# A change to a kernel

A Trainium2 kernel in Tile for eight cores. Each change is traced through the code before it is run; then its result is given, and at the end why.

## The inputs

From the reference program:

~~~python
D_MODEL = 1024
BATCH = 1
SEQ = 512
DEPTH = 2
HEAD_DIM = 64
ROPE_THETA = 10000.0
RMS_EPS = 1e-6
N_BRANCH = 3
A_HEADS = 6
A_WIDTH = A_HEADS * HEAD_DIM
A_BLOCK = 256
A_TOPK = 3
A_QCHUNK = 32
B_HEADS = 6
B_WIDTH = B_HEADS * HEAD_DIM
B_KV_DIM = HEAD_DIM
B_TOPK = 256
B_IDX_HEADS = 4
B_IDX_DIM = HEAD_DIM
B_QCHUNK = 128
C_GROUPS = ((128, 1), (512, 4), (2048, 16))
C_SLOTS = 4
C_HEADS = C_SLOTS * len(C_GROUPS)
C_WIDTH = C_SLOTS * HEAD_DIM
C_BLOCK = 128
IN_SPLITS = (A_WIDTH, A_WIDTH, A_WIDTH, A_WIDTH,
             B_WIDTH, B_KV_DIM, B_KV_DIM, B_WIDTH, B_IDX_HEADS * B_IDX_DIM, B_IDX_DIM, B_IDX_HEADS,
             C_HEADS * HEAD_DIM, C_HEADS * HEAD_DIM, C_HEADS * HEAD_DIM, C_WIDTH,
             N_BRANCH * D_MODEL)
IN_WIDTH = sum(IN_SPLITS)
IN_OFFSETS = tuple(int(o) for o in np.cumsum(IN_SPLITS)[:-1])
kernel_name = 'hybrid_moba_dsa_dilated_gated'
_drawn_inputs = setup_float32
def setup_float32(seed: int = 0) -> dict:
    key = jax.random.key(0)
    ks = jax.random.split(key, 8)
    x = jax.random.normal(ks[0], (BATCH, SEQ, D_MODEL), jnp.float32)
    norm_g = 1.0 + 0.02 * jax.random.normal(ks[1], (DEPTH, D_MODEL), jnp.float32)
    w_in = jax.random.normal(ks[2], (DEPTH, D_MODEL, IN_WIDTH), jnp.float32) * D_MODEL ** -0.5
    w_br_a = jax.random.normal(ks[3], (DEPTH, A_WIDTH, D_MODEL), jnp.float32) * A_WIDTH ** -0.5
    w_br_b = jax.random.normal(ks[4], (DEPTH, B_WIDTH, D_MODEL), jnp.float32) * B_WIDTH ** -0.5
    w_br_c = jax.random.normal(ks[5], (DEPTH, C_WIDTH, D_MODEL), jnp.float32) * C_WIDTH ** -0.5
    w_out = jax.random.normal(ks[6], (DEPTH, D_MODEL, D_MODEL), jnp.float32) * D_MODEL ** -0.5
    final_norm_g = 1.0 + 0.02 * jax.random.normal(ks[7], (D_MODEL,), jnp.float32)
    return {'x': x, 'norm_g': norm_g, 'w_in': w_in, 'w_br_a': w_br_a, 'w_br_b': w_br_b,
            'w_br_c': w_br_c, 'w_out': w_out, 'final_norm_g': final_norm_g}
def setup_float32(seed=0):
    import zlib
    import numpy as np
    out = dict(_drawn_inputs(seed))
    spreads = {}
    factors = {'norm_g': 5.536, 'final_norm_g': 2.867}
    for name, (base, spread) in spreads.items():
        noise = np.random.default_rng([zlib.crc32(name.encode()), seed]).standard_normal(out[name].shape)
        drawn = base * np.exp(spread * noise) if base else spread * noise
        out[name] = jnp.asarray(drawn.astype(out[name].dtype))
    for name, factor in factors.items():
        out[name] = (out[name] * factor).astype(out[name].dtype)
    return out
def setup_inputs():
    return {k: jnp.asarray(v).astype(jnp.bfloat16) for k, v in setup_float32(0).items()}
~~~

## The kernel

This version passes the check below. Parts that the changes do not touch are left out, as marked.

~~~python
import ml_dtypes
import numpy as np
import concourse.bass as bass
from concourse import mybir
from concourse.kernels.custom_comms.mesh import tile_mesh_einops_device
BF = mybir.dt.bfloat16
F = mybir.dt.float32
H = mybir.dt.float16
ACT = mybir.ActivationFunctionType
OP = mybir.AluOpType
AX = mybir.AxisListType
GROUPS = [list(range(8))]
BIG = -1e30
SENT = -3e38
def input_shard_spec():
    return {}
def _tables():
    t = np.arange(512)
    inv = 1.0 / (10000.0 ** (np.arange(0, 64, 2, dtype=np.float32) / np.float32(64)))
    ang = t.astype(np.float32)[:, None] * inv.astype(np.float32)[None, :]
    cos, sin = np.cos(ang).astype(np.float32), np.sin(ang).astype(np.float32)
    r = np.arange(128)
# ... lines 23 to 48 left out
def kernel(tc, ins, outs):
# ... lines 50 to 57 left out
    def bc(ap, axis, shape):
        return ap.unsqueeze(axis).to_broadcast(shape)
    with (
# ... lines 61 to 65 left out
        tc.tile_pool(name="dram", bufs=1, space=bass.MemoryType.DRAM) as dp,
    ):
        def ps(shape, dt=F, tag="ps"):
            return pp.tile(shape, dt, name=tag, tag=tag, bufs={"ps": 3, "pB": 3, "po": 1, "pg": 1}[tag])
        def big(name, dt=F, shape=(128, 512), bufs=None):
            if dt == F:
                return wk.tile([128, 512] if len(shape) == 2 else list(shape), dt, name=name, tag="w2", bufs=8)
            return wk.tile(list(shape), dt, name=name, tag=name, bufs=bufs)
        def act(name, shape, dt=F, bufs=1):
            return ap_.tile(list(shape), dt, name=name, tag=name, bufs=bufs)
        def wview(l):
            return w_in[l].rearrange("(c p) n -> p c n", p=128)
        def ld(l, dst, off, n):
            st = 8 if n < 128 else 4 if n <= 256 else 3
            for k in range(0, 8, st):
                e = min(8, k + st)
                nc.sync.dma_start(out=dst[:, k:e], in_=wview(l)[:, k:e, bass.ds(off, n)])
        def load_o(l, dep=None):
            wk_ = wp.tile([128, 8, 2, 64], BF, name="wkv", tag="wkv")
            wi = wp.tile([128, 8, 68], BF, name="wi", tag="wi")
            wd = wp.tile([128, 8, 2, 128], BF, name="wd", tag="wd")
            wiq = wp.tile([128, 8, 256], BF, name="wiq", tag="wiq")
            wbq = wp.tile([128, 8, 384], BF, name="wbq", tag="wbq")
            W[l].update(kv=wk_, i=wi, d=wd, iq=wiq, bq=wbq)
            if dep is not None:
                for t_ in (wi, wk_[:, :, 0:2, :].rearrange("p c a n -> p c (a n)"), wiq):
                    hold(t_[0:1, :, 0], dep.to_broadcast([1, 8]))
            ld(l, wi[:], 2688, 68)
            ld(l, wk_[:, :, 0:2, :].rearrange("p c a n -> p c (a n)"), 1920, 128)
            ld(l, wiq[:], 2432, 256)
            if l == 0:
                for j in range(4):
                    nc.sync.dma_start(out=xt[:, j, :], in_=x[0, 128 * j:128 * j + 128, :])
        def dup_keys(l, which=(0, 1)):
            eng = nc.gpsimd if l else nc.vector
            for a in which:
                src = W[l]["kv"][:, :, 0, :] if a else W[l]["i"][:, :, 0:64]
                for hf in range(2):
                    eng.tensor_copy(out=W[l]["d"][:, :, a, 64 * hf:64 * hf + 64], in_=src)
        def load_q(l, dep):
            wbq = W[l]["bq"]
            hold(wbq[0:1, :, 0], dep.to_broadcast([1, 8]))
            ld(l, wbq[:], 1536, 384)
            if l == 0:
                for t_, n_ in ((cosn, "cosn"), (sinn, "sinn")):
                    hold(t_[0:1, 0:1], dep)
                    nc.sync.dma_start(out=t_[:], in_=tb[n_][:])
        def hold(tile, dep):
            nc.gpsimd.tensor_copy(out=tile, in_=dep)
        def load_a(l, dep=None):
            wa = wp.tile([128, 8, 3, 128], BF, name="wa", tag="wa")
            W[l]["a"] = wa
            if dep is not None:
                hold(wa[0:1, :, :, 0], bc(dep, 2, [1, 8, 3]))
            for i, o in enumerate((256, 640, 1024)):
                ld(l, wa[:, :, i, :], o, 128)
        def load_s(l, dep=None):
            wsl = wp.tile([128, 8, 4, 64], BF, name="ws", tag="ws")
            W[l]["s"] = wsl
            if dep is not None:
                hold(wsl[0:1, 0, :, 0], dep.to_broadcast([1, 4]))
            ld(l, wsl[:, :, 0, :], pid * 64 + c4 * 2500, 64)
            ld(l, wsl[:, :, 1, :], pid * 64 + 3012, 64)
            ld(l, wsl[:, :, 2, :], pid * 64 + 384 + c4 * 2884, 64)
            ld(l, wsl[:, :, 3, :], pid * 64 + 3780, 64)
        def load_v(l, dep=None):
            wsv = wp.tile([128, 8, 2, 64], BF, name="wsv", tag="wsv")
            W[l]["sv"] = wsv
            if dep is not None:
                hold(wsv[0:1, 0, :, 0], dep.to_broadcast([1, 2]))
            ld(l, wsv[:, :, 0, :], pid * 64 + 768 + c4 * 3268, 64)
            ld(l, wsv[:, :, 1, :], pid * 64 + 4548, 64)
        def load_g(l, dep=None):
            wg = wp.tile([128, 8, 4, 128], BF, name="wg", tag="wg")
            W[l]["g"] = wg
            if dep is not None:
                hold(wg[0:1, :, :, 0], bc(dep, 2, [1, 8, 4]))
            ld(l, wg[:, :, 3, :], pid * 128 + 1152 + d3 * 512 + d6 * 2116, 128)
            for b in range(3):
                ld(l, wg[:, :, b, :], pid * 128 + 5316 + 1024 * b, 128)
        def load_b(l, dep=None):
            wb = wp.tile([128, 8, 1024], BF, name="wb", tag="wb")
            W[l]["b"] = wb
            if dep is not None:
                hold(wb[0:1, :, 0], dep.to_broadcast([1, 8]))
            for k0, k1, nm in ((0, 3, "w_br_a"), (6, 8, "w_br_c"), (3, 6, "w_br_b")):
                v = ins[nm][l].rearrange("(c p) n -> p c n", p=128)
                for k in range(k0, k1):
                    nc.sync.dma_start(out=wb[:, k, :], in_=v[:, k - k0, :])
        def load_t(l, dep=None):
            wt = wp.tile([128, 8, 1024], BF, name="wt", tag="wt")
            W[l]["t"] = wt
            if dep is not None:
                hold(wt[0:1, :, 0], dep.to_broadcast([1, 8]))
            v = ins["w_out"][l].rearrange("(c p) n -> p c n", p=128)
            for k in range(8):
                nc.sync.dma_start(out=wt[:, k, :], in_=v[:, k, :])
        W = [{}, {}]
        eps = cst.tile([128, 1], F, name="eps")
        nc.vector.memset(eps[:], 1e-6)
        dum = cst.tile([128, 1], F, name="dum")
        nc.scalar.activation(out=dum[:], in_=eps[:], func=ACT.Sqrt)
        gin = cst.tile([24, 128], BF, name="gin")
# ... lines 169 to 171 left out
        mats = cst.tile([128, 3, 128], F, name="mats")
# ... lines 173 to 176 left out
        csown = cst.tile([128, 2, 64], F, name="csown")
        nc.scalar.dma_start(out=csown[:], in_=tb["csown"][bass.ds(pid, 1)].rearrange("o p a c -> (o p) a c"))
        b8 = lambda shape, dt=F: ap_.tile(list(shape), dt, name="b8", tag="b8", bufs=4)
        xt = b8([128, 4, 1024], BF)
        load_o(0)
        cb = cst.tile([128, 512], BF, name="cb")
        nc.scalar.dma_start(out=cb[:], in_=tb["cb"][bass.ds(pid, 1)].rearrange("o p c -> (o p) c"))
        cosn = cst.tile([128, 512], F, name="cosn")
        sinn = cst.tile([128, 512], F, name="sinn")
        m0 = cst.tile([128, 4, 512], BF, name="m0")
        m1 = cst.tile([128, 128], BF, name="m1")
        nc.sync.dma_start(out=m1[:], in_=tb["m1"][bass.ds(c4, 1)].rearrange("o p c -> (o p) c"))
        ones = cst.tile([128, 128], F, name="ones")
        nc.vector.memset(ones[:], 1.0)
        identb = cst.tile([128, 128], BF, name="identb")
        nc.vector.tensor_copy(out=identb[:], in_=ident)
        identh = cst.tile([128, 128], H, name="identh")
        nc.vector.tensor_copy(out=identh[:], in_=ident)
        permh = cst.tile([128, 128], H, name="permh")
# ... lines 196 to 198 left out
        gT = cst.tile([128, 3, 8], F, name="gT")
        nc.vector.tensor_copy(out=gT[:], in_=gp[:].rearrange("p (l c) -> p l c", l=3))
        def rstd_of(ss, n, name):
            sd = act(name + "s", [n, ss.shape[1]])
            nc.scalar.activation(out=sd[:], in_=ss, func=ACT.Sqrt, scale=1.0 / 1024, bias=eps[0:n, :])
            rs = act(name + "r", [n, ss.shape[1]])
            nc.vector.reciprocal(out=rs[:], in_=sd[:])
            return rs
        def split(t_, name, n=8):
            a_ = act(name + "h", [128, n, 64], BF)
            nc.scalar.copy(out=a_[:], in_=t_)
            b_ = act(name + "l", [128, n, 64], BF)
            nc.vector.tensor_tensor(out=b_[:], in0=t_, in1=a_[:], op=OP.subtract)
            return [a_, b_]
# ... lines 213 to 215 left out
        ET = mybir.EngineType
# ... lines 217 to 219 left out
        junk = wk.tile([128, 1024], BF, name="junk", tag="w2", bufs=8)
# ... lines 221 to 232 left out
        def seq_stats():
            ss = act("ss", [128, 4])
            for j in range(4):
                junk = wk.tile([128, 1024], BF, name="junk", tag="w2", bufs=8)
                nc.scalar.activation(out=junk[:], in_=xt[:, j, :], func=ACT.Square, accum_out=ss[:, j:j + 1])
            rs = rstd_of(ss[:], 128, "rs")
            nc.scalar.activation(out=dum[:], in_=rs[:, 0:1], func=ACT.Exp, scale=0.0)
            rq = big("rq")
            for j in range(4):
                nc.gpsimd.tensor_scalar(out=rq[:, 128 * j:128 * j + 128], in0=ones[:], scalar1=rs[:, j:j + 1], scalar2=None, op0=OP.mult)
            return rq
        def seq_rows(rq):
            pr_ = ps([128, 512])
            for j in range(4):
                mm(pr_[:, 128 * j:128 * j + 128], rq[:, 128 * j:128 * j + 128], ident, start=(j == 0), stop=(j == 3))
            nc.scalar.copy(out=rsb[:], in_=pr_[:])
            nc.gpsimd.tensor_tensor(out=cosS[:], in0=cosn[:], in1=rsb[:], op=OP.mult)
            nc.gpsimd.tensor_tensor(out=sinS[:], in0=sinn[:], in1=rsb[:], op=OP.mult)
        cso0 = act("cso0", [128, 2, 64])
        def own_scale():
            rep_ = act("repo", [64, 128])
            nc.vector.tensor_scalar(out=rep_[:], in0=ones[0:64, :], scalar1=rso[:], scalar2=None, op0=OP.mult)
            prr = ps([128, 64])
            mm(prr[:], rep_[:], ident[0:64, 0:64], start=True, stop=True)
            nc.vector.tensor_tensor(out=cso0[:], in0=csown[:], in1=bc(prr[:], 1, [128, 2, 64]), op=OP.mult)
        hh, hl = b8([128, 8, 512], BF), b8([128, 8, 512], BF)
        def xprep(k0, k1, step=lambda: None):
            for kc in range(k0, k1):
                p_ = ps([128, 4, 128], BF, tag="pB")
                for j in range(4):
                    nc.tensor.transpose(p_[:, j, :], xt[:, j, 128 * kc:128 * kc + 128], identb[:])
                pf = p_[:].rearrange("p j t -> p (j t)")
                nc.scalar.activation(out=hh[:, kc, :], in_=pf, func=ACT.Copy, scale=gT[:, 0, kc:kc + 1])
                nc.vector.scalar_tensor_tensor(out=hl[:, kc, :], in0=pf, scalar=gT[:, 0, kc:kc + 1], in1=hh[:, kc, :], op0=OP.mult, op1=OP.subtract)
                step()
        hr = hb = norm_a = norm_b = norm_c = None
        for l in range(2):
            w = W[l]
            two = l == 0
            DT = BF if two else H
            XD = F if two else H
            if l:
                man = tc.manual_schedule(engines={ET.PE, ET.Activation, ET.DVE, ET.Pool})
            QO = act("QO", [128, 4, 64])
            QB = act("QB", [128, 5, 64], XD)
# ... lines 278 to 280 left out
            def topk():
                for it in range(16):
                    m8 = top[:, 8 * it:8 * it + 8]
                    nc.vector.max(m8, swh[:])
                    yield
                    if it < 15:
                        nc.vector.match_replace(out=swh[:], in_to_replace=m8, in_values=swh[:], imm_value=SENT)
                        yield
            gen = topk()
            def tk(n=1):
                for _ in range(n):
                    next(gen, None)
            def own_mm(tiles, hq):
                n = len(tiles)
                pq = ps([128, n, 64])
                for i, lhs in enumerate(tiles):
                    for kc in range(8):
                        for s, h_ in enumerate(hq):
                            mm(pq[:, i, :], lhs(kc), h_[:, kc, :], start=(kc == 0 and s == 0), stop=(kc == 7 and s == len(hq) - 1))
                qr = big("qr")
                qrv = qr[:, 0:64 * n].rearrange("p (n c) -> p n c", c=64)
                nc.scalar.copy(out=qrv, in_=pq[:])
                return qrv, n
            def own_rope(qn, dst, cs=None, n_tk=0):
                cso = cs or csown
                qrv, n = qn
                pr_ = ps([128, n, 64])
                mm(pr_[:], perm, qrv, start=True, stop=True)
                t1 = big("t1")
                t1v = t1[:, 0:64 * n].rearrange("p (n c) -> p n c", c=64)
                nc.vector.tensor_tensor(out=t1v, in0=qrv, in1=bc(cso[:, 0, :], 1, [128, n, 64]), op=OP.mult)
                tk(n_tk)
                t2 = big("t2")
                t2v = t2[:, 0:64 * n].rearrange("p (n c) -> p n c", c=64)
                nc.vector.tensor_tensor(out=t2v, in0=pr_[:], in1=bc(cso[:, 1, :], 1, [128, n, 64]), op=OP.mult)
                tk(n_tk)
                for d, a, b in dst:
                    nc.vector.tensor_tensor(out=d, in0=t1v[:, a:b, :], in1=t2v[:, a:b, :], op=OP.add)
# ... lines 319 to 323 left out
            def ag(dst, src):
                tile_mesh_einops_device(tc, dst, src, repeat="R p c -> S p R c", replica_groups=GROUPS)
            def warm(n):
                pw = ps([128, 512], tag="pg")
                for i in range(n):
                    mm(pw[:], identb[:], ho[0][:].rearrange("p c t -> p (c t)"), start=(i == 0), stop=(i == n - 1))
# ... lines 330 to 340 left out
            def iq_rope(a):
                iqn, iwc = a
                own_rope(iqn, [(QO[:, 0:2, :], 0, 2)])
                selw = act("selw", [128, 2, 128])
                for pr in range(2):
                    nc.vector.tensor_scalar(out=selw[:, pr, :], in0=sel, scalar1=iwc[:, pr:pr + 1], scalar2=None, op0=OP.mult)
                return selw
# ... lines 348 to 350 left out
            def own_v():
                pv = ps([64, 192])
                for sl, wv_ in ((slice(0, 64), lambda kc: w["kv"][:, kc, 1, :]), (slice(64, 192), lambda kc: w["a"][:, kc, 2, :])):
                    for kc in range(8):
                        for s, h_ in enumerate(hB):
                            mm(pv[:, sl], h_[:, kc, :], wv_(kc), start=(kc == 0 and s == 0), stop=(kc == 7 and s == ns - 1))
                vo = act("vo", [64, ns, 192], DT)
                if two:
                    vof = act("vof", [64, 192])
                    nc.scalar.mul(out=vof[:], in_=pv[:], mul=rso[:])
                    nc.scalar.copy(out=vo[:, 0, :], in_=vof[:])
                    nc.vector.tensor_tensor(out=vo[:, 1, :], in0=vof[:], in1=vo[:, 0, :], op=OP.subtract)
                else:
                    nc.scalar.copy(out=vo[:, 0, :], in_=pv[:])
                return vo
            def v_x(vo):
                vdr = dp.tile([512, 192 * ns], DT, name=f"vdr{l}")
                tile_mesh_einops_device(tc, vdr[:], vo[:].rearrange("p a f -> p (a f)"), repeat="R p f -> S (R p) f", replica_groups=GROUPS)
                for j in range(4):
                    nc.sync.dma_start(out=vloc[:, j, :], in_=vdr[:].rearrange("(r j q) f -> j r q f", r=8, j=4)[j])
            BQ = [lambda kc, h=h: w["bq"][:, kc, 128 * h:128 * h + 128] for h in range(3)]
            A2 = [lambda kc: w["a"][:, kc, 1, :], lambda kc: w["a"][:, kc, 0, :]]
            A2D = [(ka[:].unsqueeze(1), 0, 1), (QB[:, 3:4, :], 1, 2)]
            BQD = [(QB[:, 0:3, :], 0, 3)]
            if two:
# ... lines 376 to 381 left out
                dep = k2[0:1, 0, 0:1]
                load_s(0, dep)
                load_q(0, dep)
                load_v(0, dep)
                load_a(0, dep)
                nc.sync.dma_start(out=m0[:], in_=tb["m0"][bass.ds(c4, 1)].rearrange("o p j c -> (o p) j c"))
# ... lines 388 to 427 left out
            def merge_a():
                lt = ps([128, 2, 64])
                nc.tensor.transpose(lt[:].rearrange("p a c -> p (a c)"), top[:], ident)
                ls = act("ls", [128, 2, 64])
                nc.vector.tensor_copy(out=ls[:, 0, :], in_=lt[:, 1, :])
                nc.vector.tensor_copy(out=ls[:, 1, :], in_=lt[:, 0, :])
                return ls
            def merge_b(ls):
                lt = ps([128, 128])
                nc.tensor.transpose(lt[:], ls[:].rearrange("p a c -> p (a c)"), ident)
                return lt
            def merge_c(lt):
                tm = big("tm")
                nc.vector.scalar_tensor_tensor(out=tm[:, 0:128], in0=top[:], scalar=-1e29, in1=lt[:, ::-1], op0=OP.max, op1=OP.max)
                thr = act("thr", [128, 1])
                nc.vector.tensor_reduce(out=thr[:], in_=tm[:, 0:128], op=OP.min, axis=AX.X)
                bsel = act("bsel", [128, 512], BF)
                nc.vector.tensor_scalar(out=bsel[:], in0=swd[:], scalar1=thr[:], scalar2=BIG, op0=OP.is_lt, op1=OP.mult)
                return bsel
            def dense(p_, lhs, mv, k0=0, k1=8):
                for kc in range(k0, k1):
                    for s, h in enumerate(hs):
                        mm(p_[:], lhs(kc), mv(h, kc), start=(kc == 0 and s == 0), stop=(kc == 7 and s == ns - 1))
            gs = b8([128, 4, 512], XD)
            gr = b8([128, 8, 4, 64], XD)
            def gx(b):
                tile_mesh_einops_device(tc, gr[:, :, b, :], gs[:, b, :], rearrange="R p (S t) -> S p R t", replica_groups=GROUPS)
            def gates():
                for b in (3, 0, 2, 1):
                    g = ps([128, 512], tag="pg")
                    for k0 in (0, 2, 4, 6):
                        dense(g, wgl(b), rt, k0, k0 + 2)
                        if k0 == 6:
                            if two:
                                gsc = big("gsc")
                                nc.vector.tensor_tensor(out=gsc[:].rearrange("p (r j q) -> p r j q", r=8, j=4), in0=g[:].rearrange("p (r j q) -> p r j q", r=8, j=4), in1=rsb[:].rearrange("p (j r q) -> p r j q", j=4, r=8), op=OP.mult)
                                g = gsc
                            nc.scalar.activation(out=gs[:, b, :], in_=g[:], func=ACT.Tanh, scale=0.5)
                            if b == 3 and not two:
                                raw = big("graw")
                                nc.scalar.copy(out=raw[:], in_=g[:])
                                tmp = big("gtmp")
                                nc.gpsimd.tensor_tensor(out=tmp[:], in0=raw[:], in1=gs[:, 3, :], op=OP.mult)
                                nc.gpsimd.tensor_tensor(out=gs[:, 3, :], in0=tmp[:], in1=raw[:], op=OP.add)
                            elif b == 3:
                                nc.vector.scalar_tensor_tensor(out=gs[:, 3, :], in0=gs[:, 3, :], scalar=1.0, in1=g[:], op0=OP.add, op1=OP.mult)
                            gx(b)
                        yield
            ggen = gates()
            def fl(n):
                for _ in range(n):
                    next(ggen, None)
            def soft_max(src, n, bias, mx):
                sm = big("sm")
                nc.vector.tensor_tensor_reduce(out=sm[:, 0:n], in0=src, in1=bias, scale=1.0, scalar=-3e38, op0=OP.add, op1=OP.max, accum_out=mx)
                tk()
                nm = act("nm", [128, 1], F, bufs=6)
                nc.vector.tensor_scalar(out=nm[:], in0=mx, scalar1=-0.125, scalar2=None, op0=OP.mult)
                return sm, nm
            def soft_exp(sn, n, den, P):
                nc.scalar.activation(out=P, in_=sn[0][:, 0:n], func=ACT.Exp, bias=sn[1][:], scale=0.125, accum_out=den)
            pay0 = act("pay0", [128, 4, 66])
            pay1 = act("pay1", [128, 4, 66])
            def s0_score(qi, p_=None):
                n = 128 * (qi + 1)
                if p_ is None:
                    p_ = ps([128, 512])
                mm(p_[:, 0:n], qk[0][0:64, 128 * qi:128 * qi + 128], qk[1][0:64, 0:n], start=True, stop=True)
                return p_
            def s0_soft(qi, p_):
                n = 128 * (qi + 1)
                sn = soft_max(p_[:, 0:n], n, m0[:, qi, 0:n], pay0[:, qi, 65:66])
                P = wk.tile([128, n], H, name="P0", tag=f"P0_{qi}", bufs=1)
                soft_exp(sn, n, pay0[:, qi, 64:65], P[:, 0:n])
                return P
            def pt_of(P, n):
                pT = ps([128, 4, 128], H)
                for kb in range(n):
                    nc.tensor.transpose(pT[:, kb, :], P[:, 128 * kb:128 * kb + 128], identh[:])
                PT = big("PT", H, (128, 4, 128), bufs=3)
                nc.scalar.copy(out=PT[:, 0:n, :], in_=pT[:, 0:n, :])
                return PT
            def s0_pv(qi, PT):
                for kb in range(qi + 1):
                    for s, v in enumerate(vs):
                        mm(po0[:, qi, :], PT[:, kb, :], v[:, 0, kb, :], start=(kb == 0 and s == 0), stop=(kb == qi and s == ns - 1))
            def loc_score(i, tag="ps"):
                p_ = ps([128, 512], tag="pB" if i else tag)
                qi, kk = (i - 1, kgb) if i else (3, kga[:])
                for hf in range(2):
                    lo = 64 * hf
                    mm(p_[lo:lo + 64, :], QB[lo:lo + 64, qi, :], knat(kk, lo, lo + 64), start=True, stop=True)
                return p_
            def loc_max(i, p_):
                mx = act("mx", [128, 1], F, bufs=4)
                return soft_max(p_[:], 512, (bsel if i else cb)[:], mx[:])
            def loc_exp(sn):
                den = act("den", [128, 1], F, bufs=4)
                P = wk.tile([128, 512], H, name="P", tag="P", bufs=2)
                soft_exp(sn, 512, den[:], P[:])
                return P, den
            def loc_norm(P, den):
                rden = act("rden", [128, 1], F, bufs=4)
                nc.vector.reciprocal(out=rden[:], in_=den[:])
                Pn = big("Pn", H, bufs=2)
                nc.vector.tensor_scalar(out=Pn[:], in0=P[:], scalar1=rden[:], scalar2=None, op0=OP.mult)
                return Pn
            def loc_pv(i, PT):
                for hf in range(2):
                    vc = 0 if i else 64 + 64 * hf
                    for kb in range(4):
                        for s in range(ns):
                            mm(yl[64 * hf:64 * hf + 64, i, :], vl[:, kb, s, vc:vc + 64], PT[:, kb, 64 * hf:64 * hf + 64], start=(kb == 0 and s == 0), stop=(kb == 3 and s == ns - 1))
            y2 = act("y2", [128, 8, 64], XD)
            def gate_y(dst, src):
                nc.vector.scalar_tensor_tensor(out=y2[:, dst[0]:dst[1], :], in0=src, scalar=0.5, in1=gr[:, dst[0]:dst[1], 3, :], op0=OP.mult, op1=OP.mult)
            def splity(lo, hi, name):
                v = y2[:, lo:hi, :]
                return [v] if not two else [t[:] for t in split(v, name, hi - lo)]
            def branch(b, ks, ysrc):
                z = ps([128, 8, 64], tag="pB")
                for m in range(8):
                    for i, (k, o) in enumerate(ks):
                        for s, y_ in enumerate(ysrc):
                            mm(z[:, m, :], w["b"][:, k, 128 * m:128 * m + 128], y_[:, o, :], start=(i == 0 and s == 0), stop=(i == len(ks) - 1 and s == ns - 1))
                return z
            def gated(b, z, lo=0, hi=8):
                u = big("u", shape=(128, 8, 64))
                nc.vector.scalar_tensor_tensor(out=u[:, lo:hi, :], in0=gr[:, lo:hi, b, :], scalar=1.0, in1=z[:, lo:hi, :], op0=OP.add, op1=OP.mult)
                return u
            pis = []
            for pr in range(2):
                pi = ps([128, 512], tag="ps" if two else "pB")
                for hf in range(2):
                    lo = 64 * hf
                    mm(pi[lo:lo + 64, :], QO[lo:lo + 64, pr, :], knat(kgi, lo, lo + 64), start=True, stop=True)
                pis.append(pi)
            wr = [big("wr"), big("wr")]
            nc.vector.tensor_scalar(out=wr[0][:], in0=pis[0][:], scalar1=0.0, scalar2=None, op0=OP.max)
            nc.scalar.activation(out=wr[1][:], in_=pis[1][:], func=ACT.Relu)
            pq0 = ps([128, 512], tag="pg")
            if two:
                xprep(3, 5)
            else:
                bqn = own_mm(BQ, hB)
            psc = ps([128, 512])
            for hf in range(2):
                for pr in range(2):
                    mm(psc[:, 256 * hf:256 * hf + 256], selw[:, pr, :], wr[pr][:, 256 * hf:256 * hf + 256], start=(pr == 0), stop=(pr == 1))
            for hf in range(2):
                lo = 64 * hf
                nc.vector.tensor_tensor(out=swh[lo:lo + 64, :], in0=psc[lo:lo + 64, 256 * hf:256 * hf + 256], in1=cb[lo:lo + 64, 256 * hf:256 * hf + 256], op=OP.add)
            tk()
            nc.vector.tensor_tensor(out=swd[:], in0=psc[:], in1=cb[:], op=OP.add)
            tk()
            if two:
                xprep(5, 8, tk)
                qr = [wk.tile([128, 512], XD, name="qrs", tag="qrs", bufs=2) for _ in range(2)]
                rq = seq_stats()
                tk(2)
                dense(pq0, wsl(0), nat)
                nc.scalar.copy(out=qr[0][:], in_=pq0[:])
                pq1 = ps([128, 512], tag="pB")
                dense(pq1, wsl(1), nat)
                nc.scalar.copy(out=qr[1][:], in_=pq1[:])
                bqn = own_mm(BQ, hB)
                seq_rows(rq)
                tk(10)
                own_rope(bqn, BQD, cso0, 1)
                a2n = own_mm(A2, hB)
                tk(3)
                vo = own_v()
                tk(1)
                own_rope(a2n, A2D, cso0, 1)
                v_x(vo)
                ag(kga[:], ka[:])
                load_b(0, kga[0:1, 0, 0:1])
            else:
                vo = own_v()
                own_rope(a2n, A2D, None, 1)
                ag(kga[:], ka[:])
                v_x(vo)
                load_t(1, ka[0:1, 0:1])
                own_rope(bqn, BQD, None, 1)
                tk(2)
            if not two:
                dense(pq0, wsl(0), nat)
                qr = [wk.tile([128, 512], XD, name="qrs", tag="qrs", bufs=2) for _ in range(2)]
                nc.scalar.copy(out=qr[0][:], in_=pq0[:])
            t1 = [big("t1")]
            nc.gpsimd.tensor_tensor(out=t1[0][:], in0=qr[0][:], in1=cs_[:], op=OP.mult)
            pmat = perm if two else permh[:]
            qk = [act(f"qk{i}", [128, 512], XD) for i in range(2)]
            def rope_q():
                pr0 = ps([128, 512])
                mm(pr0[:], pmat, qr[0][:], start=True, stop=True)
                t2 = big("t2")
                if not two:
                    prs = big("prs")
                    nc.scalar.copy(out=prs[:], in_=pr0[:])
                    nc.gpsimd.tensor_tensor(out=t2[:], in0=prs[:], in1=sn_[:], op=OP.mult)
                    nc.gpsimd.tensor_tensor(out=pi4(qk[0]), in0=resv(t1[0]), in1=resv(t2), op=OP.add)
                    nc.gpsimd.tensor_tensor(out=qk[0][0:64, :], in0=t1[0][0:64, :], in1=t2[0:64, :], op=OP.add)
                    return
                nc.vector.tensor_tensor(out=t2[:], in0=pr0[:], in1=sn_[:], op=OP.mult)
                nc.vector.tensor_tensor(out=pi4(qk[0]), in0=resv(t1[0]), in1=resv(t2), op=OP.add)
                nc.gpsimd.tensor_tensor(out=qk[0][0:64, :], in0=t1[0][0:64, :], in1=t2[0:64, :], op=OP.add)
            def rope_k():
                pr1 = ps([128, 512])
                mm(pr1[:], pmat, qr[1][:], start=True, stop=True)
                t2 = big("t2")
                nc.vector.tensor_tensor(out=t2[:], in0=pr1[:], in1=sn_[:], op=OP.mult)
                tk()
                nc.vector.tensor_tensor(out=qk[1][:], in0=t1[1][:], in1=t2[:], op=OP.add)
            def k_dense():
                pq1 = ps([128, 512], tag="pg")
                dense(pq1, wsl(1), nat)
                nc.scalar.copy(out=qr[1][:], in_=pq1[:])
                t1.append(big("t1"))
                nc.gpsimd.tensor_tensor(out=t1[1][:], in0=qr[1][:], in1=cs_[:], op=OP.mult)
            vf = act("vf", [128, 512], XD)
            pvs = []
            def v_dense(k0=0, k1=8):
                if k0 == 0:
                    pvs.append(ps([128, 512], tag="pg"))
                dense(pvs[0], wsl(2), nat, k0, k1)
                if k1 == 8 and two:
                    nc.vector.tensor_tensor(out=vf[:], in0=pvs[0][:], in1=rsb[:], op=OP.mult)
                elif k1 == 8:
                    nc.scalar.copy(out=vf[:], in_=pvs[0][:])
            idn = ident if two else identh[:]
            vs = [act("vs0", [128, 2, 4, 64], DT)]
            if two:
                vs.append(act("vs1", [128, 2, 4, 64], BF))
            def v_trans():
                for sl in (1, 0):
                    pvt = ps([128, 4, 64], XD)
                    for j in range(4):
                        src = vf[64:128, j::4] if sl else vf[0:64, 128 * j:128 * j + 128]
                        nc.tensor.transpose(pvt[:, j, :], src, idn[64 * sl:64 * sl + 64, 64 * sl:64 * sl + 64])
                    nc.scalar.copy(out=vs[0][:, sl], in_=pvt[:])
                    if two:
                        nc.vector.tensor_tensor(out=vs[1][:, sl], in0=pvt[:], in1=vs[0][:, sl], op=OP.subtract)
            def s1_score():
                p1 = ps([128, 4, 128])
                for a in range(4):
                    mm(p1[:, a, :], identb[:], m1[:], start=True, stop=False)
                    mm(p1[:, a, :], qk[0][64:128, 128 * a:128 * a + 128], qk[1][64:128, a::4], start=False, stop=True)
                return p1
            def s1_soft(p1):
                nc.vector.tensor_reduce(out=pay1[:, :, 65], in_=p1[:], op=OP.max, axis=AX.X)
                tk()
                nm4 = act("nm4", [128, 4])
                nc.vector.tensor_scalar(out=nm4[:], in0=pay1[:, :, 65], scalar1=-0.125, scalar2=None, op0=OP.mult)
                P1 = wk.tile([128, 512], H, name="P1", tag="P1", bufs=1)
                for a in range(4):
                    nc.scalar.activation(out=P1[:, 128 * a:128 * a + 128], in_=p1[:, a, :], func=ACT.Exp, bias=nm4[:, a:a + 1], scale=0.125, accum_out=pay1[:, a, 64:65])
                return P1
            def s1_out(PT1):
                for a in range(4):
                    for s, v in enumerate(vs):
                        mm(po1[:, a, :], PT1[:, a, :], v[:, 1, a, :], start=(s == 0), stop=(s == ns - 1))
                nc.scalar.copy(out=pay1[:, :, 0:64], in_=po1)
                tile_mesh_einops_device(tc, r1[:], pay1[:], rearrange="R (S p) a f -> S (p a) R f", replica_groups=GROUPS)
            r1 = act("r1", [64, 8, 66])
            r0 = act("r0", [64, 8, 66])
            pB = []
            r1g = r1[:].rearrange("p (g s) f -> p g s f", g=2)
            ee = act("ee", [64, 3, 4])
            def combine_a():
                mc = act("mc", [64, 4])
                nc.vector.tensor_tensor(out=mc[:], in0=r0[:, 4:8, 65], in1=r1[:, 0:4, 65], op=OP.max)
                nc.vector.tensor_tensor(out=mc[:], in0=mc[:], in1=r1[:, 4:8, 65], op=OP.max)
                ed = act("ed", [64, 3, 4])
                nc.vector.tensor_tensor(out=ed[:, 0, :], in0=r0[:, 4:8, 65], in1=mc[:], op=OP.subtract)
                nc.vector.tensor_tensor(out=ed[:, 1:3, :], in0=r1g[:, :, :, 65], in1=bc(mc[:], 1, [64, 2, 4]), op=OP.subtract)
                nc.scalar.activation(out=ee[:], in_=ed[:], func=ACT.Exp, scale=0.125)
            y0 = act("y0", [64, 8, 64])
            def combine_b():
                wd = act("wd", [64, 3, 4])
                nc.vector.tensor_tensor(out=wd[:, 0, :], in0=ee[:, 0, :], in1=r0[:, 4:8, 64], op=OP.mult)
                nc.vector.tensor_tensor(out=wd[:, 1:3, :], in0=ee[:, 1:3, :], in1=r1g[:, :, :, 64], op=OP.mult)
                dw = act("dw", [64, 8])
                nc.vector.tensor_copy(out=dw[:, 0:4], in_=r0[:, 0:4, 64])
                nc.vector.tensor_tensor(out=dw[:, 4:8], in0=wd[:, 0, :], in1=wd[:, 1, :], op=OP.add)
                nc.vector.tensor_tensor(out=dw[:, 4:8], in0=dw[:, 4:8], in1=wd[:, 2, :], op=OP.add)
                rw = act("rw", [64, 8])
                nc.vector.reciprocal(out=rw[:], in_=dw[:])
                w1 = act("w1", [64, 2, 4])
                nc.vector.tensor_tensor(out=w1[:], in0=ee[:, 1:3, :], in1=bc(rw[:, 4:8], 1, [64, 2, 4]), op=OP.mult)
                nc.vector.tensor_tensor(out=rw[:, 4:8], in0=rw[:, 4:8], in1=ee[:, 0, :], op=OP.mult)
                nc.vector.tensor_tensor(out=y0[:], in0=r0[:, :, 0:64], in1=bc(rw[:], 2, [64, 8, 64]), op=OP.mult)
                y1 = big("y1", shape=(64, 8, 64))
                nc.vector.tensor_tensor(out=y1[:], in0=r1[:, :, 0:64], in1=bc(w1[:].rearrange("p g s -> p (g s)"), 2, [64, 8, 64]), op=OP.mult)
                nc.vector.tensor_tensor(out=y0[:, 4:8, :], in0=y0[:, 4:8, :], in1=y1[:, 0:4, :], op=OP.add)
                nc.vector.tensor_tensor(out=y0[:, 4:8, :], in0=y0[:, 4:8, :], in1=y1[:, 4:8, :], op=OP.add)
            def combine_t():
                yg = ps([128, 4, 64])
                for i in range(4):
                    nc.tensor.transpose(yg[:, i, :], y0[:].rearrange("p r f -> p (r f)")[:, 128 * i:128 * i + 128], ident[0:64, 0:64])
                return yg
            if two:
                v_dense()
                rope_q()
                load_t(0, t1[0][0:1, 0:1])
                t1.append(big("t1"))
                nc.gpsimd.tensor_tensor(out=t1[1][:], in0=qr[1][:], in1=cs_[:], op=OP.mult)
                load_o(1, t1[1][0:1, 0:1])
                pB.append(loc_score(1))
                tk(2)
                rope_k()
                pB.append(loc_score(2))
                pB.append(loc_score(3))
                fl(3)
                tk(32)
                ls = merge_a()
                fl(1)
                lt = merge_b(ls)
                fl(2)
                bsel = merge_c(lt)
                snB = [loc_max(1, pB[0])]
                PB = [loc_exp(snB[0])]
                p1 = s1_score()
                fl(2)
                snB.append(loc_max(2, pB[1]))
                PB.append(loc_exp(snB[1]))
                Pn1 = loc_norm(*PB[0])
                snB.append(loc_max(3, pB[2]))
                PTB1 = pt_of(Pn1, 4)
                PB.append(loc_exp(snB[2]))
                Pn2 = loc_norm(*PB[1])
                s03 = s0_score(3)
                P1 = s1_soft(p1)
                fl(1)
                yl = ps([128, 4, 64], tag="pB")
                loc_pv(1, PTB1)
                PTB2 = pt_of(Pn2, 4)
                Pn3 = loc_norm(*PB[2])
                P3 = s0_soft(3, s03)
                fl(1)
                load_s(1, gr[0:1, 0, 3, 0:1])
                loc_pv(2, PTB2)
                PTB3 = pt_of(Pn3, 4)
                v_trans()
                PT1 = pt_of(P1, 4)
                fl(2)
                loc_pv(3, PTB3)
                PT3 = pt_of(P3, 4)
                s02 = s0_score(2)
                P2 = s0_soft(2, s02)
                gate_y((3, 6), yl[:, 1:4])
                yb = splity(3, 6, "yb")
                po01 = ps([128, 2, 4, 64], tag="po")
                po0, po1 = po01[:, 0], po01[:, 1]
                s1_out(PT1)
                load_q(1, r1[0:1, 0, 0:1])
                s01 = s0_score(1)
                Pb1 = s0_soft(1, s01)
                fl(1)
                s0_pv(3, PT3)
                PT2 = pt_of(P2, 3)
                s00 = s0_score(0)
                Pb0 = s0_soft(0, s00)
                fl(1)
                pA = loc_score(0)
                snA = loc_max(0, pA)
                PA = loc_exp(snA)
                s0_pv(2, PT2)
                PTb1 = pt_of(Pb1, 2)
                fl(1)
                load_v(1, gr[0:1, 0, 0, 0:1])
                PTb0 = pt_of(Pb0, 1)
                PnA = loc_norm(*PA)
                fl(1)
                s0_pv(1, PTb1)
                s0_pv(0, PTb0)
                nc.scalar.copy(out=pay0[:, :, 0:64], in_=po0)
                tile_mesh_einops_device(tc, r0[:], pay0[:], rearrange="R (S p) j f -> S (j p) R f", replica_groups=GROUPS)
                PTA = pt_of(PnA, 4)
                fl(1)
                loc_pv(0, PTA)
                gate_y((2, 3), yl[:, 0:1])
                load_a(1, r0[0:1, 0, 0:1])
                dup_keys(1)
                combine_a()
                fl(1)
                zB = branch(1, ((3, 0), (4, 1), (5, 2)), yb)
                combine_b()
                fl(3)
                yg = combine_t()
                gate_y((0, 2), yg[:, 0:2, :])
                ya = splity(0, 3, "ya")
                gate_y((6, 8), yg[:, 2:4, :])
                yc = splity(6, 8, "yc")
                fl(32)
                nc.scalar.activation(out=dum[:], in_=gs[:, 1, 0:1], func=ACT.Sqrt, scale=0.0)
                load_g(1, gr[0:1, 0, 1, 0:1])
                zA = branch(0, ((0, 0), (1, 1), (2, 2)), ya)
                zC = branch(2, ((6, 0), (7, 1)), yc)
                warm(7)
                uA = gated(0, zA)
                uB = gated(1, zB)
                nc.vector.tensor_tensor(out=uA[:], in0=uA[:], in1=uB[:], op=OP.add)
                load_b(1)
            else:
                tk(2)
                k_dense()
                for i in range(3):
                    pB.append(loc_score(1 + i))
                rope_q()
                tk(8)
                rope_k()
                v_dense()
                tk(8)
                pA = loc_score(0, "po")
                fl(2)
                p1 = s1_score()
                s03 = s0_score(3)
                s02 = s0_score(2)
                P1 = s1_soft(p1)
                fl(2)
                P3 = s0_soft(3, s03)
                P2 = s0_soft(2, s02)
                tk(32)
                sx = ps([128, 512])
                s0_score(1, sx)
                s0_score(0, sx[:, 256:384])
                ls = merge_a()
                Pb1 = s0_soft(1, sx)
                lt = merge_b(ls)
                Pb0 = s0_soft(0, sx[:, 256:384])
                bsel = merge_c(lt)
                v_trans()
                fl(1)
                snB = [loc_max(1, pB[0])]
                PB = [loc_exp(snB[0])]
                PT1 = pt_of(P1, 4)
                snA = loc_max(0, pA)
                PT3 = pt_of(P3, 4)
                fl(1)
                po01 = ps([128, 2, 4, 64], tag="po")
                po0, po1 = po01[:, 0], po01[:, 1]
                s1_out(PT1)
                PA = loc_exp(snA)
                snB.append(loc_max(2, pB[1]))
                PB.append(loc_exp(snB[1]))
                s0_pv(3, PT3)
                PT2 = pt_of(P2, 3)
                fl(1)
                Pn1 = loc_norm(*PB[0])
                snB.append(loc_max(3, pB[2]))
                s0_pv(2, PT2)
                PTb1 = pt_of(Pb1, 2)
                PTb0 = pt_of(Pb0, 1)
                fl(1)
                PB.append(loc_exp(snB[2]))
                Pn2 = loc_norm(*PB[1])
                PTB1 = pt_of(Pn1, 4)
                s0_pv(1, PTb1)
                s0_pv(0, PTb0)
                nc.scalar.copy(out=pay0[:, :, 0:64], in_=po0)
                tile_mesh_einops_device(tc, r0[:], pay0[:], rearrange="R (S p) j f -> S (j p) R f", replica_groups=GROUPS)
                fl(2)
                yl = ps([128, 4, 64], tag="pB")
                loc_pv(1, PTB1)
                PTB2 = pt_of(Pn2, 4)
                Pn3 = loc_norm(*PB[2])
                fl(2)
                PnA = loc_norm(*PA)
                loc_pv(2, PTB2)
                PTB3 = pt_of(Pn3, 4)
                combine_a()
                PTA = pt_of(PnA, 4)
                fl(1)
                loc_pv(3, PTB3)
                loc_pv(0, PTA)
                gate_y((2, 6), yl[:])
                combine_b()
                fl(32)
                yb = [y2[:, 3:6, :]]
                zB = branch(1, ((3, 0), (4, 1), (5, 2)), yb)
                nc.scalar.activation(out=dum[:], in_=gs[:, 1, 0:1], func=ACT.Sqrt, scale=0.0)
                yg = combine_t()
                gate_y((0, 2), yg[:, 0:2, :])
                gate_y((6, 8), yg[:, 2:4, :])
                ya, yc = [y2[:, 0:3, :]], [y2[:, 6:8, :]]
                zA = branch(0, ((0, 0), (1, 1), (2, 2)), ya)
                zC = branch(2, ((6, 0), (7, 1)), yc)
                warm(4)
                uB = gated(1, zB)
                uA = gated(0, zA)
                nc.vector.tensor_tensor(out=uA[:], in0=uA[:], in1=uB[:], op=OP.add)
            last = (2, zC)
            mg = act("vf", [128, 8, 64], XD)
            mss = []
            for hf in range(2):
                lo, hi = 4 * hf, 4 * hf + 4
                uC = gated(*last, lo, hi)
                nc.vector.tensor_tensor(out=mg[:, lo:hi, :], in0=uA[:, lo:hi, :], in1=uC[:, lo:hi, :], op=OP.add)
                ms = [mg[:, lo:hi, :]] if not two else [t[:] for t in split(mg[:, lo:hi, :], f"mg{hf}", 4)]
                mss.append(ms)
            xT2 = act("xT", [128, 8, 64], F, bufs=2)
            sq = big("sq", shape=(128, 8, 64))
            xg = big("xg", shape=(128, 8, 64))
            pss = ps([128, 64], tag="po") if two else None
            psf = None if two else ps([64, 1], tag="po")
            if l == 0:
                ho = [act("hoh", [128, 8, 64], BF), act("hol", [128, 8, 64], BF)]
            px = [ps([128, 4, 64]) for _ in range(2)]
            def wout(hf, m0_, m1_):
                for n in range(4):
                    for m in range(m0_, m1_):
                        for s, m_ in enumerate(mss[m // 4]):
                            mm(px[hf][:, n, :], w["t"][:, m, 512 * hf + 128 * n:512 * hf + 128 * n + 128], m_[:, m % 4, :], start=(n == 0 and m == 0 and s == 0), stop=(n == 3 and m == 7 and s == ns - 1))
            def post(hf):
                nl, nh = 4 * hf, 4 * hf + 4
                nc.vector.scalar_tensor_tensor(out=xT2[:, nl:nh, :], in0=px[hf][:], scalar=0.5, in1=xT[:, nl:nh, :], op0=OP.mult, op1=OP.add)
                nc.scalar.activation(out=sq[:, nl:nh, :], in_=xT2[:, nl:nh, :], func=ACT.Square)
                nc.vector.tensor_tensor(out=xg[:, nl:nh, :], in0=xT2[:, nl:nh, :], in1=bc(gT[:, l + 1, nl:nh], 2, [128, 4, 64]), op=OP.mult)
                if l == 0:
                    nc.scalar.copy(out=ho[0][:, nl:nh, :], in_=xg[:, nl:nh, :])
                    nc.vector.tensor_tensor(out=ho[1][:, nl:nh, :], in0=xg[:, nl:nh, :], in1=ho[0][:, nl:nh, :], op=OP.subtract)
            wout(0, 0, 4)
            wout(0, 4, 8)
            post(0)
            wout(1, 0, 8)
            if two:
                for kc in range(4):
                    mm(pss[:], ones[:], sq[:, kc, :], start=(kc == 0), stop=False)
                post(1)
                for kc in range(4, 8):
                    mm(pss[:], ones[:], sq[:, kc, :], start=False, stop=(kc == 7))
            else:
                fpo = [ps([64, 512]), ps([64, 512], tag="pg")]
                def ftr(hf):
                    for c in range(4):
                        nc.tensor.transpose(fpo[hf][:, 128 * c:128 * c + 128], xg[:, 4 * hf + c, :], ident)
                sqr = big("sqr")[:, 0:128].rearrange("p (h t) -> p h t", h=2)
                def fred(hf):
                    nc.vector.tensor_reduce(out=sqr[:, hf, :], in_=sq[:, 4 * hf:4 * hf + 4, :].rearrange("p c t -> p t c"), op=OP.add, axis=AX.X)
                    mm(psf[:], sqr[:, hf, :], ones[:, 0:1], start=(hf == 0), stop=(hf == 1))
                ftr(0)
                fred(0)
                post(1)
                fred(1)
                ftr(1)
            xT = xT2
            def norm_a():
                sd = act("rxs", [128, 64])
                nc.scalar.activation(out=sd[:], in_=pss[:], func=ACT.Sqrt, scale=1.0 / 1024, bias=eps[:])
                return sd
            def norm_b(sd):
                rst = act("rxr", [128, 64])
                nc.vector.reciprocal(out=rst[:], in_=sd[:])
                cso1 = act("cso0", [128, 2, 64])
                nc.vector.tensor_tensor(out=cso1[:], in0=csown[:], in1=bc(rst[:], 1, [128, 2, 64]), op=OP.mult)
                nc.scalar.activation(out=dum[:], in_=rst[:, 0:1], func=ACT.Exp, scale=0.0)
                return rst, cso1
            def norm_c(rst):
                hb_ = act("hb", [128, 8, 64], H)
                nc.vector.tensor_tensor(out=hb_[:], in0=xg[:], in1=bc(rst[:], 1, [128, 8, 64]), op=OP.mult)
                return hb_
# ... lines 990 to 995 left out
        for hf in range(2):
# ... lines 997 to 1001 left out
            fa = ap_.tile([64, 8, 512], BF, name="b8", tag="b8", bufs=4)
# ... lines 1003 to 1007 left out
~~~

## The check

Each version is built for the chip and then run in the instruction-level simulator with its race detector on. The run must end, and the outputs must be finite and agree with the reference within bounds. A version can fail by a data race, a semaphore race, a deadlock, NaN or inf, wrong values, a read of memory that it has not written, or a refusal by the build. The simulator fills memory that was never written with NaN and refuses most reads of bytes that still belong to an earlier tile. Tile gives a tile its slot at its first write; tiles of one tag take their slots in the order in which the code first writes them, while other ready work may be reordered; a deadlock over slots is found when the kernel is built.

## Change 1, to the kernel above

~~~diff
--- before.py
+++ after.py
@@ -595,7 +595,7 @@
                 tk(10)
                 own_rope(bqn, BQD, cso0, 1)
                 a2n = own_mm(A2, hB)
-                tk(3)
+                tk(6)
                 vo = own_v()
                 tk(1)
                 own_rope(a2n, A2D, cso0, 1)
@@ -734,86 +734,81 @@
                 nc.gpsimd.tensor_tensor(out=t1[1][:], in0=qr[1][:], in1=cs_[:], op=OP.mult)
                 load_o(1, t1[1][0:1, 0:1])
                 pB.append(loc_score(1))
-                tk(2)
-                rope_k()
-                pB.append(loc_score(2))
-                pB.append(loc_score(3))
-                fl(3)
+                fl(2)
                 tk(32)
                 ls = merge_a()
-                fl(1)
+                pB.append(loc_score(2))
                 lt = merge_b(ls)
-                fl(2)
+                pB.append(loc_score(3))
                 bsel = merge_c(lt)
                 snB = [loc_max(1, pB[0])]
                 PB = [loc_exp(snB[0])]
-                p1 = s1_score()
-                fl(2)
+                rope_k()
+                fl(1)
                 snB.append(loc_max(2, pB[1]))
                 PB.append(loc_exp(snB[1]))
                 Pn1 = loc_norm(*PB[0])
+                pA = loc_score(0, "po")
                 snB.append(loc_max(3, pB[2]))
                 PTB1 = pt_of(Pn1, 4)
                 PB.append(loc_exp(snB[2]))
                 Pn2 = loc_norm(*PB[1])
+                p1 = s1_score()
                 s03 = s0_score(3)
-                P1 = s1_soft(p1)
                 fl(1)
                 yl = ps([128, 4, 64], tag="pB")
                 loc_pv(1, PTB1)
                 PTB2 = pt_of(Pn2, 4)
                 Pn3 = loc_norm(*PB[2])
-                P3 = s0_soft(3, s03)
-                fl(1)
-                load_s(1, gr[0:1, 0, 3, 0:1])
+                P1 = s1_soft(p1)
+                snA = loc_max(0, pA)
+                fl(1)
                 loc_pv(2, PTB2)
                 PTB3 = pt_of(Pn3, 4)
+                PA = loc_exp(snA)
+                P3 = s0_soft(3, s03)
+                fl(1)
+                load_s(1, gr[0:1, 0, 3, 0:1])
                 v_trans()
+                s02 = s0_score(2)
+                fl(1)
+                loc_pv(3, PTB3)
                 PT1 = pt_of(P1, 4)
-                fl(2)
-                loc_pv(3, PTB3)
+                P2 = s0_soft(2, s02)
+                PnA = loc_norm(*PA)
                 PT3 = pt_of(P3, 4)
-                s02 = s0_score(2)
-                P2 = s0_soft(2, s02)
-                gate_y((3, 6), yl[:, 1:4])
-                yb = splity(3, 6, "yb")
                 po01 = ps([128, 2, 4, 64], tag="po")
                 po0, po1 = po01[:, 0], po01[:, 1]
                 s1_out(PT1)
                 load_q(1, r1[0:1, 0, 0:1])
                 s01 = s0_score(1)
                 Pb1 = s0_soft(1, s01)
-                fl(1)
-                s0_pv(3, PT3)
-                PT2 = pt_of(P2, 3)
                 s00 = s0_score(0)
                 Pb0 = s0_soft(0, s00)
                 fl(1)
-                pA = loc_score(0)
-                snA = loc_max(0, pA)
-                PA = loc_exp(snA)
+                s0_pv(3, PT3)
+                PTA = pt_of(PnA, 4)
+                PT2 = pt_of(P2, 3)
+                fl(1)
+                loc_pv(0, PTA)
                 s0_pv(2, PT2)
                 PTb1 = pt_of(Pb1, 2)
-                fl(1)
-                load_v(1, gr[0:1, 0, 0, 0:1])
                 PTb0 = pt_of(Pb0, 1)
-                PnA = loc_norm(*PA)
                 fl(1)
                 s0_pv(1, PTb1)
                 s0_pv(0, PTb0)
                 nc.scalar.copy(out=pay0[:, :, 0:64], in_=po0)
                 tile_mesh_einops_device(tc, r0[:], pay0[:], rearrange="R (S p) j f -> S (j p) R f", replica_groups=GROUPS)
-                PTA = pt_of(PnA, 4)
-                fl(1)
-                loc_pv(0, PTA)
-                gate_y((2, 3), yl[:, 0:1])
+                gate_y((2, 6), yl[:])
+                yb = splity(3, 6, "yb")
+                load_v(1, gr[0:1, 0, 0, 0:1])
+                fl(2)
+                combine_a()
+                zB = branch(1, ((3, 0), (4, 1), (5, 2)), yb)
+                combine_b()
                 load_a(1, r0[0:1, 0, 0:1])
                 dup_keys(1)
-                combine_a()
-                fl(1)
-                zB = branch(1, ((3, 0), (4, 1), (5, 2)), yb)
-                combine_b()
-                fl(3)
+                fl(2)
                 yg = combine_t()
                 gate_y((0, 2), yg[:, 0:2, :])
                 ya = splity(0, 3, "ya")
@@ -825,8 +820,8 @@
                 zA = branch(0, ((0, 0), (1, 1), (2, 2)), ya)
                 zC = branch(2, ((6, 0), (7, 1)), yc)
                 warm(7)
+                uB = gated(1, zB)
                 uA = gated(0, zA)
-                uB = gated(1, zB)
                 nc.vector.tensor_tensor(out=uA[:], in0=uA[:], in1=uB[:], op=OP.add)
                 load_b(1)
             else:
~~~

### Trace

1. Hunks in order.
 - `tk(3)`→`tk(6)`: three more top-k steps on `top`/`swh` before `own_v`.
 - Layer-0 body: `rope_k()` moves after `merge_c` and the first `loc_exp`. `loc_score(2)` and `loc_score(3)` (tag pB) go between the merges. `loc_score(0, "po")` comes earlier and in another tag. `s1_score`, the soft-max calls, `v_trans` and the transposes move. The two `gate_y` calls on `yl` become one. `load_v`, `load_a`, `dup_keys` and the `fl` counts move.
 - Tail: `uB` before `uA`.
 - Shapes, tags and buffer counts stay.

2. Top-k. `topk` yields after 16 `max` and 15 `match_replace`, 31 steps. Does it still finish before `merge_a` reads `top`? `tk(32)` directly precedes `ls = merge_a()`, and extra `next(gen, None)` calls do nothing. `tk(6)` only draws steps earlier, after `swh` is written. The `tk()` inside the later `rope_k` is empty. Closed.

3. `rope_k` moved. Who reads `qk[1]` before it is written? `loc_score` reads `QB` and `kgb`/`kga`; the merges read `top`, `ls`, `swd`. The first readers are `p1 = s1_score()` and `s03 = s0_score(3)`, both after `rope_k`. `t1[1]` was appended before it. Closed.

4. Gate counts. `gx(b)` is traced on the 4th, 8th, 12th and 16th step for b = 3, 0, 2, 1. The new running sums: `fl(2)`=2; after `rope_k` 3; after `s03` 4; after `snA` 5; after `P3` 6. Then `load_s(1, gr[0:1, 0, 3, 0:1])` needs 4: met. After `s02` 7; after `Pb0` 8; after `PT2` 9; after `PTb0` 10. `gate_y((2, 6), yl[:])` needs b=3, and `load_v(1, gr[0:1, 0, 0, 0:1])` needs 8: both met. Then 12, 14, and `fl(32)` ends at 16 before `load_g`, `gs[:, 1, 0:1]` and `uB` read branch 1. No read of unwritten `gr`.

5. Tag ps, three slots, in write order: pr0, merge_a, merge_b, pr1, PTB1's pT, p1, s03, PTB2's pT, PTB3's pT, two pvt, s02, PT1's, PT3's, s01, s00, PTA's, PT2's, PTb1's, PTb0's, yg. The fullest point is p1, s03 and PTB2's pT: exactly three. PTB2's copy follows, and `s1_soft(p1)` frees p1 before PTB3. `P3` frees s03 before `v_trans`. s02 lives across PT1's transposes only: two. No need for a fourth slot.

6. Tag pB, three slots: scores 1, 2, 3, then `yl`. `yl` is first written by `loc_pv(1, PTB1)`, after all three `loc_max` calls. zB, zA and zC come after; `gate_y((2, 6), yl[:])` precedes zB. `pq1` was copied to `qr[1]` earlier. Closed.

7. Tag po, one slot. Can pA block po01? pA's only reader is `snA = loc_max(0, pA)`, before `s1_out(PT1)` first writes po01. `pss` comes after `copy(out=pay0...)`. pA is 512 fp32, one bank, and its two halves are on different quadrants. `kga` and `QB[:, 3:4]` were written before. Closed. Tag pg: `v_dense` finishes before the first gate step, each gate ends before the next, `warm(7)` follows `fl(32)`.

8. SBUF tags. P (2): PB0, PB1, `Pn1` frees one, PB2, `Pn2`, `Pn3`, then PA: at most two. Pn (2): each is transposed before two more are made. PT (3): PTB1, PTB2 and PTB3 are each consumed before the next; PT1 and PT3, then PTA and PT2, then PTb1 and PTb0: at most two. mx, den and rden (4) serve four calls. nm (6): nmA waits for PA while few others live. w2 (8): t1[1] now spans tm and sm1, plus t2, then sm and gsc tiles; well under eight. Each tag is feasible in code order, so no slot cycle arises.

9. Accumulation in `yl`. The Trainium skill says `first_mm` clears bits over the whole bank on the written quadrants. Does a later `loc_pv` cut an open group? Code order is 1, 2, 3, 0, each with its own columns and finished before the next begins. PTB2 is produced after `loc_pv(1)`'s input, so earlier groups become ready first. In po01, `s1_out` precedes `s0_pv(3)`, as before. Cleared bits on finished groups leave data intact.

10. Values. `yl[:, 0]` goes to y2 row 2 and `yl[:, 1:4]` to rows 3–5, the same map as the old two calls. `splity(3, 6)` follows the write; `splity(0, 3)` reads rows 0–1 after `combine_t` and row 2 after `gate_y`. All four `s0_soft` and `s0_pv` calls remain, before the pay0 exchange. `combine_a` follows that exchange.

11. Weight holds. `load_q` reads r1 after `s1_out`; `load_a` reads r0 after its exchange. The older `ws`, `sv`, `bq`, `a` tiles had their layer-0 readers earlier. A Pool queue waiting on gr or r0 waits only on exchanges traced earlier. `uB`/`uA` are swapped, the sum is the same.

12. No fault found. The riskiest new access is pA in the single po bank; `snA = loc_max(0, pA)` before `s1_out` closes it. Left-out lines (`knat`, `wgl`, pool sizes) are not altered. Forecast: passes.

Verdict before the run: it passes the check (chance of passing: 91 in 100).

### Result

The version passed the check.

## Why change 1 passed

A near version read memory that it had not written, or went out of bounds:

~~~text
concourse.bass_interp.WorkerFailure: Worker process crashed during simulation: 1 (exit code 1), 2 (exit code 1), 3 (exit code 1), 4 (exit code 1), 5 (exit code 1), 7 (exit code 1)
Worker 1 raised RuntimeError: Attempt to read data for sbuf tensor b8_410 (id: 66) accessed memory that's potentially conflicting with
- b8_134 (line 179, id: 12)
(The other workers' errors are in this exception's `raised`, and on stderr.)
~~~

From that version to this one:

~~~diff
--- before.py
+++ after.py
@@ -735,4 +735,5 @@
                 load_o(1, t1[1][0:1, 0:1])
                 pB.append(loc_score(1))
+                fl(2)
                 tk(32)
                 ls = merge_a()
@@ -755,4 +756,5 @@
                 p1 = s1_score()
                 s03 = s0_score(3)
+                fl(1)
                 yl = ps([128, 4, 64], tag="pB")
                 loc_pv(1, PTB1)
@@ -763,11 +765,12 @@
                 fl(1)
                 loc_pv(2, PTB2)
+                PTB3 = pt_of(Pn3, 4)
                 PA = loc_exp(snA)
                 P3 = s0_soft(3, s03)
-                PTB3 = pt_of(Pn3, 4)
+                fl(1)
+                load_s(1, gr[0:1, 0, 3, 0:1])
                 v_trans()
                 s02 = s0_score(2)
-                fl(2)
-                load_s(1, gr[0:1, 0, 3, 0:1])
+                fl(1)
                 loc_pv(3, PTB3)
                 PT1 = pt_of(P1, 4)
@@ -800,5 +803,5 @@
                 yb = splity(3, 6, "yb")
                 load_v(1, gr[0:1, 0, 0, 0:1])
-                fl(5)
+                fl(2)
                 combine_a()
                 zB = branch(1, ((3, 0), (4, 1), (5, 2)), yb)
@@ -806,5 +809,5 @@
                 load_a(1, r0[0:1, 0, 0:1])
                 dup_keys(1)
-                fl(3)
+                fl(2)
                 yg = combine_t()
                 gate_y((0, 2), yg[:, 0:2, :])
~~~

The version holds because every part of `gr` is written, in traced order, before something reads it. `gates()` runs one quarter of a branch per `fl` step, so `gx(b)` is traced at steps 4, 8, 12 and 16 for b = 3, 0, 2, 1.

`load_s(1, gr[0:1, 0, 3, 0:1])` needs step 4 and stands after 6. `load_v(1, gr[0:1, 0, 0, 0:1])` needs step 8 and stands after 10: 2, 3, 4, 5, 6, 7, 8, 9, 10.

In the near version the sums are 1, 2, then 4 at `load_s`, then 5, 6, 7 at `load_v`. The eighth step came only in the `fl(5)` behind it. `hold` therefore read branch 0 of `gr` with no write traced before it. The message names a b8 tile whose memory may still belong to an earlier b8 tile: likely `gr` over the slot of `xt`, since `xt`, `hh`, `hl` and `gs` account for the four buffers.

The added `fl(2)` before `tk(32)` and `fl(1)` after `s0_score(3)` put three more steps before `load_v`, where one was missing. The rule comes from the code (generator order) and from the message. Tile orders a read only behind writes already traced.

On a chip. No chip run of this version is shown, and a pass in the simulator leaves that open.

The trace in hindsight. The forecast was right. Step 4 decided it: its running sum, 10 at `load_v` against a need of 8, is the count that the near version misses with 7. One sentence in step 1 is false: it says that tags stay, although `pA` goes from tag ps to po, as the layer-0 bullet before it says and step 7 allows for.

Step 12 named pA as the riskiest access; the near run points instead to the `load_v` read that step 4 had closed. Step 9 rests on a guess, since "earlier groups become ready first" does not by itself fix the scheduler's order. Step 11 leans on the left-out `wp` pool for slot reuse, and step 8 estimates w2 without a full sum.

The pass settles these doubts for the build and the simulator.

To carry over. When gate steps driven by a generator are moved among consumers, sum the steps before each read of the gathered tile and compare with the step at which that slice's exchange is traced, including reads that serve only as a dependency.
